# Forward pass of a two-layer modulated transformer with attention and expert retrieval

A Trainium2 kernel in Tile, and a series of changes to it. Each change is traced through the code, then its result is given.

The kernel runs two layers of `mixer` and `peer`, then two layers of `ffn` and `mixer2`, on one core, with weights streamed from HBM by `nc.sync.dma_start` and split into high and low float32r parts for three-term matmuls. `mixer` runs latent attention, a Fourier branch and a 31-tap convolution, whose outputs are gated by `zg` tiles kept in a ring of `ring` slots that the two `st["wukv"]` tiles share. Modulation vectors come from the generator `mods()`: each `next` issues one quarter of an `adaln` group, four steps complete a group of four columns, and `fill` and `need` count those steps in `filled`. `interleave` mixes a main generator with a filler by declared cost, so Python issue order decides which value a later read sees. Semaphores and slot waits are derived from tile accesses; `ad` has a PSUM bank of its own beside the up to seven that `banks` hands out.

## The inputs

The reference program's inputs, by name, type and shape:

~~~text
x: float32 [1, 256, 1024]
c: float32 [1, 1024]
ctx: float32 [1, 256, 1024]
c_ctx: float32 [1024]
w_mod: float32 [2, 1024, 6144]
b_mod: float32 [2, 6144]
g_norm1: float32 [2, 1024]
w_in: float32 [2, 1024, 4256]
g_ckv: float32 [2, 128]
w_ukv: float32 [2, 128, 1024]
g_cq: float32 [2, 256]
w_uq: float32 [2, 256, 768]
g_qn: float32 [2, 96]
g_kn: float32 [2, 96]
w_dw: float32 [2, 31, 1, 256]
b_dw: float32 [2, 256]
g_cln: float32 [2, 256]
b_cln: float32 [2, 256]
wb_attn: float32 [2, 512, 1024]
wb_fnet: float32 [2, 256, 1024]
wb_conv: float32 [2, 256, 1024]
w_out: float32 [2, 1024, 1024]
g_norm2: float32 [2, 1024]
w_query: float32 [2, 1024, 1024]
sub_keys: float32 [2, 8, 2, 128, 64]
u_tab: float32 [2, 16384, 1024]
v_tab: float32 [2, 16384, 1024]
c_2: float32 [1, 1024]
rel_bias_2: float32 [32, 16]
ada_w_2: float32 [2, 1024, 9216]
ada_b_2: float32 [2, 9216]
norm_pre_2: float32 [2, 3, 1024]
norm_post_2: float32 [2, 3, 1024]
ffn_w_gate_2: float32 [2, 2, 1024, 2816]
ffn_w_up_2: float32 [2, 2, 1024, 2816]
ffn_w_down_2: float32 [2, 2, 2816, 1024]
mix_w_in_2: float32 [2, 1024, 2304]
mix_b_in_2: float32 [2, 2304]
mix_w_out_2: float32 [2, 1024, 1024]
attn_sinks_2: float32 [2, 8]
group_gain_2: float32 [2, 1024]
~~~

## The kernel

This version passes the check below. Parts that the changes do not touch are left out, as marked.

~~~python
import math
from contextlib import ExitStack, contextmanager
import numpy as np
import concourse.bass as bass
import concourse.bacc as bacc
import concourse.tile as tile
from concourse import mybir
from concourse.bass_utils import run_bass_kernel_spmd
F32 = mybir.dt.float32
F32R = mybir.dt.float32r
U32 = mybir.dt.uint32
I32 = mybir.dt.int32
AF = mybir.ActivationFunctionType
OP = mybir.AluOpType
AX = mybir.AxisListType
PSUM = bass.MemoryType.PSUM
DRAM = bass.MemoryType.DRAM
P = 128
D = 1024
T = 256
L = 2
EPS = 1e-6
NH = 8
QKH = 96
DFF = 2816
NF = DFF // P
NEG = -1e30
LOW = -3.0e38
STAIR = [16 // (i + 1) for i in range(16)]
NCAND = sum(STAIR)
SHIFT = 383
def _layout(parts):
    off, o = {}, 0
    for name, n in parts:
        off[name] = (o, o + n)
        o += n
    return off, o
VOFF, NV = _layout(
# ... lines 39 to 47 left out
COFF, NC = _layout(
# ... lines 49 to 53 left out
NCR = COFF["cs"][0]
def _constants():
    c = np.zeros((P, NC), np.float32)
    def put(name, a):
        a = np.asarray(a, np.float32)
        c[: a.shape[0], COFF[name][0] : COFF[name][0] + a.shape[1]] = a
# ... lines 60 to 65 left out
    col = np.tile(np.arange(64, dtype=np.float32), rows)
# ... lines 67 to 69 left out
    sgn = np.tile(np.concatenate([-np.ones(8), np.ones(8)]), 2)
# ... lines 71 to 93 left out
def _blocks(w, cols=None):
    k, m = w.shape
    return w.reshape(k // P, P, m // P, P).transpose(2, 1, 0, 3)
def _pieces(w):
    k, m = w.shape
    return np.ascontiguousarray(
        w.reshape(k // P, P, m // P, P).transpose(2, 0, 1, 3).reshape(-1, 8, P, P).transpose(0, 2, 1, 3)
    )
def _col(v):
    return np.asarray(v).reshape(-1, P).T
def prepare(i):
# ... lines 105 to 110 left out
    def put(name, v):
        vecs[:, VOFF[name][0] : VOFF[name][1]] = v
# ... lines 113 to 141 left out
    def mod(w):
        n = w.shape[1] // 512
        w = w.reshape(2, 4, P, n, 2, T).transpose(3, 4, 0, 2, 1, 5)
        return np.ascontiguousarray(w).reshape(n * 4, P, 8, P)
# ... lines 146 to 181 left out
    return {k: np.ascontiguousarray(v) for k, v in a.items()}
def interleave(main, filler, ratio, drain=False):
    owed = 0.0
    for cost in main:
        owed += cost * ratio
        while owed > 0:
            c = next(filler, None)
            if c is None:
                owed = -1e18
                break
            owed -= c
    if drain:
        for _ in filler:
            pass
def cols_of(s):
    return slice(s * T, s * T + T)
class Kernel:
    def __init__(self, tc, A, out, ctx, stop=None):
        self.tc, self.nc, self.A, self.out, self.ctx, self.stop = tc, tc.nc, A, out, ctx, stop
        self.n = 0
        self.filler, self.filled = iter(()), 0
    def fill(self, n):
        for _ in range(n):
            self.filled += 1
            next(self.filler, None)
    def need(self, n):
        self.fill(max(0, n - self.filled))
    def uid(self, s):
        self.n += 1
        return f"{s}_{self.n}"
    def pool(self, name, bufs=1, **k):
        return self.tc.tile_pool(name=name, bufs=bufs, reuse_waits="tile", **k)
    def t(self, pool, shape, tag, dt=F32, bufs=None):
        return pool.tile(shape, dt, name=self.uid(tag), tag=tag, bufs=bufs)
    def ps(self, tag):
        if tag == "ad":
            return self.t(self.psum0, [P, 512], tag, bufs=1)
        return self.t(self.psum, [P, 512], tag, bufs=self.psb[tag])
    @contextmanager
    def banks(self, **psb):
        with self.pool(self.uid("psum"), space=PSUM) as self.psum:
            self.psb = psb
            yield
    @contextmanager
    def more_weights(self, n, raw):
        with self.pool(self.uid("wq")) as wq:
            keep = self.slots
            self.slots = {k: self.slots[k] + [wq] * c for k, c in (("raw", raw), ("wh", n), ("wl", n))}
            yield
            self.slots = keep
    def wt(self, tag):
        pools = self.slots[tag]
        i = self.turn.get(tag, 0)
        self.turn[tag] = i + 1
        pool = pools[i % len(pools)]
        return self.t(pool, [P, 8, P], tag, F32 if tag == "raw" else F32R, bufs=pools.count(pool))
    def v(self, name):
        a, b = VOFF[name]
        return self.vecs[:, a:b]
    def c(self, name):
        a, b = COFF[name]
        return self.consts[:, a:b]
    def cload(self, tile_, name, n=1):
        a = COFF[name][0]
        self.nc.sync.dma_start(tile_, self.A["consts"][:, a : a + tile_.shape[1]])
    def setup(self):
        nc, A = self.nc, self.A
        e = self.ctx.enter_context
        self.cp = e(self.pool("cp"))
        self.sm = e(self.pool("sm"))
        wq = e(self.pool("wq"))
        self.turn = {}
# ... lines 254 to 271 left out
        nc.vector.memset(self.nhalf, -0.5)
        th = self.t(self.sm, [P, 8, 3], "cth")
        nc.scalar.activation(th, ct, AF.Tanh, scale=0.5)
        sl = self.t(self.sm, [P, 8, 3], "csl")
        nc.vector.scalar_tensor_tensor(sl, th, 1.0, ct, op0=OP.add, op1=OP.mult)
        self.cpad = []
# ... lines 278 to 284 left out
    def split(self, src, h, l):
        self.nc.scalar.activation(h, src, AF.Copy)
        self.nc.vector.tensor_sub(l, src, h.bitcast(F32))
    def raw(self, ap):
        r = self.wt("raw")
        self.nc.sync.dma_start(r, ap)
        return r
    def piece(self, ap):
        r = self.raw(ap)
        h = self.wt("wh")
        l = self.wt("wl")
        self.split(r, h, l)
        return h, l
    def stream(self, name, first):
        state = {}
        def get(blk):
            p = blk // 8
            if p not in state:
                for q in [q for q in state if q < p - 4]:
                    del state[q]
                state[p] = self.piece(self.A[name][first + p])
            h, l = state[p]
            return h[:, blk % 8], l[:, blk % 8]
        return get
    def mm3(self, out, wh, wl, xh, xl, start, stop):
        mm = self.nc.tensor.matmul
        mm(out, wh, xh, start=start, stop=False)
        mm(out, wh, xl, start=False, stop=False)
        mm(out, wl, xh, start=False, stop=stop)
    def linear(self, get, nk, ms, rhs, evac, n=T, lead=1):
        ms = list(ms)
        xh, xl = rhs
        for grp in [ms[:lead]] + [[m] for m in ms[lead:]]:
            pss = [self.ps("mm") for _ in grp]
            for k in range(nk):
                for m, ps in zip(grp, pss):
                    wh, wl = get(m * nk + k)
                    self.mm3(ps[:, :n], wh, wl, xh(k)[:, :n], xl(k)[:, :n], k == 0, k == nk - 1)
            for m, ps in zip(grp, pss):
                evac(m, ps[:, :n])
    def adaln(self, name, first, groups, mod, cpad, bias, ns):
        nc = self.nc
        for g in groups:
            pm = self.ps("ad")
            for q in range(4):
                ch, kh = q // 2, q % 2
                r = self.raw(self.A[name][4 * (first + g) + q])
                rv = r.rearrange("p (a b) c -> p a (b c)", a=4)
                for j in range(4):
                    nc.tensor.matmul(
                        pm[32 * j : 32 * j + 32, ch * T : (ch + 1) * T], cpad[:, 4 * kh + j, :], rv[:, j, :],
                        start=kh == 0, stop=kh == 1, tile_position=(0, 32 * j),
                    )
                if q < 3:
                    yield 1.0
            part = self.t(self.sm, [P, 4, P], "adap")
            nc.scalar.activation(part.rearrange("p a b -> p (a b)"), pm, AF.Copy)
            pt = self.ps("ad")
            ptv = pt.rearrange("p (a b) -> p a b", a=4)
            for m in range(4):
                nc.tensor.transpose(ptv[:, m, :], part[:, m, :], self.ident)
            red = self.t(self.sm, [P, 4, 2], "adar")
            nc.vector.tensor_reduce(
                red[:, :, 0:ns], ptv.rearrange("p m (j c) -> p m c j", j=4)[:, :, 0:ns, :], axis=AX.X, op=OP.add
            )
            nc.vector.tensor_tensor(
                mod[:, 4 * g : 4 * g + 4, :],
                red[:, :, 0:ns],
                bias[:, 4 * g : 4 * g + 4].unsqueeze(2).to_broadcast([P, 4, ns]),
                op=OP.add,
            )
            yield 1.0
    def gains(self, mod, s, g, gv, tag):
        o = self.t(self.sm, [P, 8], tag)
        self.nc.vector.scalar_tensor_tensor(o, mod[:, 8 * g : 8 * g + 8, s], 1.0, gv, op0=OP.add, op1=OP.mult)
        return o
    def square_add(self, acc, ap, first, scale=1.0):
        nc = self.nc
        if first:
            nc.scalar.activation(acc, ap, AF.Square, scale=scale)
        else:
            sq = self.t(self.sm, [P, T], "sq", bufs=3)
            nc.scalar.activation(sq, ap, AF.Square, scale=scale)
            nc.vector.tensor_tensor(acc, acc, sq, op=OP.add)
    def track(self, d, s):
        cols = slice(s * T, s * T + T)
        self.square_add(self.ssq[:, cols], self.xt[:, d, cols], d == 0)
    def token_sums(self, accs, tag="sc"):
        ps = self.ps(tag)
        for i, (acc, one) in enumerate(accs):
            for j in range(2):
                o = (2 * i + j) * P
                self.nc.tensor.matmul(ps[:, o : o + P], acc[:, j * P : j * P + P], one, start=True, stop=True)
        return ps.rearrange("p (a j c) -> p a j c", j=2, c=P)[:, : len(accs), :, 0]
    def pow_half(self, x):
        r = self.t(self.sm, [P, 2], "dgr", bufs=4)
        self.nc.gpsimd.tensor_tensor(r, x, self.nhalf[:, 0:2], op=OP.pow)
        return r
    def spread(self, r, n, tag="sc"):
        nc = self.nc
        dm = self.t(self.sm, [P, 2, P], "dm", bufs=1)
        rb = self.ps(tag)
        for i in range(2):
# ... lines 388 to 390 left out
    def rstd(self, acc, n, keep=None, tag="sc"):
        nc = self.nc
        v = self.token_sums([(acc, self.ones)], tag)[:, 0]
        if keep is not None:
            nc.vector.tensor_copy(keep, v)
        dg = self.t(self.sm, [P, 2], "dg", bufs=2)
        nc.vector.tensor_scalar(dg, v, n * EPS, None, op0=OP.add)
        return self.spread(self.pow_half(dg), n, tag)
    def rms(self, aps, n, tag="sc"):
        acc = self.t(self.sm, [P, T], "rms", bufs=1)
        for j, ap in enumerate(aps):
            self.square_add(acc, ap, j == 0)
        return self.rstd(acc, n, tag=tag)
    def scaled_split(self, x, rb, a, sh, h, l):
        nc = self.nc
        u = self.t(self.sm, [P, T], "nu", bufs=3)
        nc.vector.scalar_tensor_tensor(u, x, a, rb, op0=OP.mult, op1=OP.mult)
        if sh is None:
            nc.scalar.activation(h, u, AF.Copy)
            nc.vector.tensor_sub(l, u, h.bitcast(F32))
        else:
            nc.scalar.activation(h, u, AF.Identity, bias=sh)
            nc.vector.scalar_tensor_tensor(l, u, sh, h.bitcast(F32), op0=OP.add, op1=OP.subtract)
    def norm_mod(self, parts):
        rbs = [self.rstd(self.ssq[:, p[0]], D) for p in parts]
        for d in range(8):
            for rb, (cols, a, sh, h, l) in zip(rbs, parts):
                self.scaled_split(self.xt[:, d, cols], rb, a[:, d : d + 1], sh[:, d : d + 1], h(d), l(d))
    def rope(self, z, tt, n):
        nc = self.nc
        cos = self.c("cos")[:, tt * 32 : tt * 32 + 32]
        sin = self.c("sin")[:, tt * 32 : tt * 32 + 32]
        tmp = self.t(self.sm, [P, T], "nu", bufs=3)[:, : n * 32].rearrange("p (n c) -> p n c", c=32)
        zv = z.rearrange("p n (g b e) -> p n g b e", g=2, b=2)
        tv = tmp.rearrange("p n (g b e) -> p n g b e", g=2, b=2)
# ... lines 426 to 433 left out
    def transpose_heads(self, src, dst, scale):
        nc = self.nc
        for h0 in (0, 4):
# ... lines 437 to 440 left out
            if h0 == 0:
                nc.scalar.activation(dst(h0), src_v, AF.Copy, scale=scale[:QKH])
            else:
                nc.vector.tensor_scalar(dst(h0), src_v, scale[:QKH], None, op0=OP.mult)
    def kv_part(self, l, s, st):
# ... lines 446 to 450 left out
        for tt in range(2):
# ... lines 452 to 454 left out
            nc.tensor.transpose(pt[:, 0:32], krT[:, tt * P : (tt + 1) * P], self.ident[:32, :32])
            nc.scalar.activation(kr[:, 0, :], pt[:, 0:32], AF.Copy)
            ssr = self.t(ap, [P, 2], "ssr", bufs=2)
            j32 = self.t(ap, [P, 32], "j32", bufs=1)
# ... lines 459 to 491 left out
    def q_part(self, l, s, st):
        nc, ap = self.nc, self.ap
        cq = [st["cq"][:, j, cols_of(s)] for j in range(2)]
        rb = self.rms(cq, 256, "nm")
        wuq = [self.wt("raw").rearrange("p a b -> p (a b)")[:, 0:768] for _ in range(2)]
        for j in range(2):
            nc.sync.dma_start(wuq[j], self.A["wuq"][l][:, j])
        for j in range(2):
            nc.vector.scalar_tensor_tensor(
                cq[j], cq[j], self.v(f"gcq{l}")[:, j : j + 1], rb, op0=OP.mult, op1=OP.mult
            )
        qT = st["qT"] = self.t(ap, [P, 8, T], "qT", bufs=1)
        for tt in range(2):
            q = self.t(ap, [P, 8, QKH], "kt", bufs=2)
            ss = self.t(ap, [P, 8], "ss", bufs=2)
            for half in range(2):
                sq = self.t(ap, [P, 512], "p", bufs=3)[:, 0:384].rearrange("p (h c) -> p h c", h=4)
                pq = self.ps("sc")
                for j in range(2):
                    nc.tensor.matmul(
                        pq[:, :384], cq[j][:, tt * P : (tt + 1) * P], wuq[j][:, half * 384 : half * 384 + 384],
                        start=j == 0, stop=j == 1,
                    )
                hh = slice(4 * half, 4 * half + 4)
                pv = pq[:, :384].rearrange("p (h c) -> p h c", h=4)
                nc.scalar.activation(sq, pv, AF.Square)
                nc.vector.tensor_reduce(ss[:, hh], sq, axis=AX.X, op=OP.add)
                nc.scalar.activation(q[:, hh, :], pv, AF.Copy)
            nc.vector.tensor_scalar(ss, ss, 1.0 / QKH, EPS, op0=OP.mult, op1=OP.add)
            rq = self.t(ap, [P, 8], "rk", bufs=2)
            nc.gpsimd.tensor_tensor(rq, ss, self.nhalf[:, 0:8], op=OP.pow)
            nc.vector.tensor_tensor(q, q, rq.unsqueeze(2).to_broadcast([P, 8, QKH]), op=OP.mult)
            qr = q[:, :, 64:96]
            nc.vector.tensor_tensor(qr, qr, self.gqk[:, 0, :].unsqueeze(1).to_broadcast([P, 8, 32]), op=OP.mult)
            if s == 0:
                self.rope(qr, tt, 8)
            self.transpose_heads(q, lambda h0: qT[:QKH, h0 : h0 + 4, tt * P : (tt + 1) * P], self.v(f"gq{l}"))
    def attention(self, l, s, st):
        nc, ap = self.nc, self.ap
        qT = st["qT"]
        kts = [0, 1, 2, 3] if s == 0 else [2, 3]
        nk = len(kts) * P
        k0 = kts[0] * P
        scale = QKH ** -0.5
        ao = [t[:, :, cols_of(s)] for t in st["ao"]]
        for hp in range(4):
            po = self.ps("nm")
            for h in (2 * hp, 2 * hp + 1):
                o0 = 64 * (h % 2)
                for qt in range(2):
                    sc = self.ps("sc")
                    nc.tensor.matmul(
                        sc[:, :nk], qT[:QKH, h, qt * P : (qt + 1) * P], self.kT[:QKH, h, k0 : k0 + nk], start=True, stop=True
                    )
                    p = self.softmax(ap, sc[:, :nk], nk, scale)
                    pt = self.ps("tr")
                    for j in range(len(kts)):
                        nc.tensor.transpose(pt[:, j * P : (j + 1) * P], p[:, j * P : (j + 1) * P], self.ident)
                    pT = self.t(ap, [P, 512], "pT", bufs=2)
                    nc.scalar.activation(pT[:, :nk], pt[:, :nk], AF.Copy)
                    for j, kt in enumerate(kts):
                        nc.tensor.matmul(
                            po[o0 : o0 + 64, qt * P : (qt + 1) * P], self.vsb[:, kt, h, :], pT[:, j * P : (j + 1) * P],
                            start=j == 0, stop=j == len(kts) - 1,
                        )
                    yield 1.0 + nk / 512
            self.split2(po[:, :T], ao[0][:, hp], ao[1][:, hp])
    def split2(self, src, h, l):
        self.nc.scalar.activation(h, src, AF.Copy)
        self.nc.vector.tensor_sub(l, src, h.bitcast(F32))
    def softmax(self, pool, sc, nk, scale):
        nc = self.nc
        mx = self.t(self.sm, [P, 4], "mx", bufs=4)
        nc.vector.reduce_max(mx[:, 0:1], sc, axis=AX.X)
        nc.vector.tensor_scalar(mx[:, 1:2], mx[:, 0:1], -scale, None, op0=OP.mult)
# ... lines 567 to 571 left out
    def fnet(self, l, s, st):
        nc = self.nc
        zf = st["zf"][:, :, cols_of(s)]
        cs = self.t(self.sm, [P, T], "nu", bufs=3)
        self.cload(cs, "cs")
        ctn = self.wt("raw").rearrange("p a b -> p (a b)")
# ... lines 578 to 580 left out
        for cc in range(2):
            for tt in range(2):
                pz = self.ps("sc")
                nc.tensor.matmul(pz[:, :T], zf[:, cc, tt * P : (tt + 1) * P], cs, start=True, stop=True)
                nc.scalar.activation(ab[:, tt, cc, :], pz[:, :T], AF.Copy)
        fh, fl = st["f"]
        for cc in range(2):
# ... lines 588 to 595 left out
    def conv(self, l, st, n):
# ... lines 597 to 601 left out
        for cc in range(2):
# ... lines 603 to 605 left out
            )
        yield 1.3
        for k in range(1, 31):
            for cc in range(2):
# ... lines 610 to 612 left out
                )
            yield 1.3
    def conv_norm(self, l, st, n):
        nc = self.nc
        acc = st["acc"]
        pm = self.ps("sc")
        for cc in range(2):
            nc.tensor.matmul(pm[:, :n], self.ones, acc[:, cc], start=cc == 0, stop=cc == 1)
        for cc in range(2):
            nc.vector.scalar_tensor_tensor(
                acc[:, cc], pm[:, :n], -1.0 / 256, acc[:, cc], op0=OP.mult, op1=OP.add
            )
        for s in range(n // T):
            cols = cols_of(s)
            rb = self.rms([acc[:, 0, cols], acc[:, 1, cols]], 256)
            for cc in range(2):
                g, b = self.v(f"gcln{l}")[:, cc : cc + 1], self.v(f"bcln{l}")[:, cc : cc + 1]
                y = self.t(self.sm, [P, T], "nu", bufs=3)
                nc.vector.scalar_tensor_tensor(y, acc[:, cc, cols], g, rb, op0=OP.mult, op1=OP.mult)
                nc.vector.tensor_scalar(y, y, b, None, op0=OP.add)
                th = self.t(self.sm, [P, T], "sq", bufs=3)
                nc.scalar.activation(th, y, AF.Tanh, scale=0.5)
                nc.vector.scalar_tensor_tensor(acc[:, cc, cols], th, 1.0, y, op0=OP.add, op1=OP.mult)
    def mixer(self, l):
        nc = self.nc
        streams = (1, 0) if l == 0 else (0,)
        n = T * len(streams)
        ring = 6 if l == 0 else 12
        mod = self.mod1[l]
        st = {}
        with ExitStack() as es:
            mp = self.mp = es.enter_context(self.pool(f"mp{l}"))
            hs = self.t(mp, [P, 2, 8, 512], "hs", F32R)
            rhs = (lambda k: hs[:, 0, k], lambda k: hs[:, 1, k])
            st["ao"] = [self.t(mp, [P, 4, n], f"ao{j}", F32R) for j in range(2)]
            st["f"] = [self.t(mp, [P, 2, n], f"f{j}", F32R) for j in range(2)]
            zg = {}
            win = self.stream("win", 33 * l)
            gates = iter(range(24))
            def gate(i):
                def e(m, ps):
                    z = zg[i] = self.t(mp, [P, 512], "zg", bufs=ring)[:, :n]
                    nc.scalar.activation(z, ps, AF.Tanh, scale=0.5)
                self.linear(win, 8, [9 + i], rhs, e, n=n)
            with self.banks(mm=2, sc=2, tr=2, nm=1), self.pool(f"ap{l}") as ap:
                self.ap = ap
                self.gqk = self.t(ap, [P, 2, 32], "gqk")
                nc.sync.dma_start(self.gqk, self.A["gqk"][l].partition_broadcast(P))
                self.kT = self.t(ap, [P, 8, 512], "kT")
                self.vsb = self.t(ap, [P, 4, 8, 64], "vsb")
                parts = []
                for s in (1, 0):
# ... lines 665 to 676 left out
                def e1(m, ps):
                    j = (m - 1) % 2
                    if m == 0:
                        nc.scalar.activation(st["ckv"], ps, AF.Copy)
                    elif m < 3:
                        nc.scalar.activation(st["cq"][:, j], ps, AF.Copy)
                    elif m < 5:
                        nc.scalar.activation(st["zf"][:, j], ps, AF.Copy)
                    elif m < 7:
                        nc.scalar.activation(tg[:, j, :n], ps, AF.Tanh, scale=0.5)
                        nc.vector.tensor_scalar(tg[:, j, :n], tg[:, j, :n], 0.5, 0.5, op0=OP.mult, op1=OP.add)
                    else:
                        nc.vector.tensor_tensor(
                            u[:, j, :, 15 : 15 + T], ps.rearrange("p (s t) -> p s t", t=T),
                            tg[:, j, :n].rearrange("p (s t) -> p s t", t=T), op=OP.mult,
                        )
                if l == 0:
                    self.linear(win, 8, range(2), rhs, e1, n=n, lead=2)
                else:
                    self.linear(win, 8, [0], rhs, e1, n=512)
                kr = self.wt("raw")[:, :, 0:32]
                nc.sync.dma_start(kr, self.A["wkr"][l])
                krh, krl = self.wt("wh")[:, :, 0:32], self.wt("wl")[:, :, 0:32]
                self.split(kr, krh, krl)
                pk = self.ps("mm")
                for k in range(8):
                    self.mm3(pk[:32], krh[:, k], krl[:, k], rhs[0](k), rhs[1](k), k == 0, k == 7)
                nc.scalar.activation(st["krT"], pk[:32], AF.Copy)
                if l == 1:
                    self.linear(win, 8, [1], rhs, e1, n=n)
                self.linear(win, 8, range(2, 9), rhs, e1, n=n)
                st["wukv"] = [self.t(mp, [P, 512], "zg", bufs=ring) for _ in range(2)]
                for j, w in enumerate(st["wukv"]):
                    nc.sync.dma_start(w, self.A["wukv"][l][:, 512 * j : 512 * j + 512])
                def main():
                    self.q_part(l, streams[0], st)
                    yield 6.0
                    for s in (1, 0):
                        self.kv_part(l, s, st)
                        yield 6.0
                    for s in streams:
                        if s != streams[0]:
                            self.q_part(l, s, st)
                            for _ in cg:
                                pass
                            self.conv_norm(l, st, n)
                            yield 6.0
                        for x in self.attention(l, s, st):
                            for _ in range(c):
                                next(cg, None)
                            yield x
                g, f, c = self.rate["gate", l]
                cg = self.conv(l, st, n)
                def rest():
                    for i in range(ring):
                        if i == ring // 2:
                            for s in streams:
                                self.fnet(l, s, st)
                                yield 4.0
                        gate(next(gates))
                        yield n / 100
                        for j in range(g):
                            self.fill(1)
                            yield 0.6
                interleave(main(), rest(), self.ratio[l], drain=True)
                for _ in cg:
                    pass
                if len(streams) == 1:
                    self.conv_norm(l, st, n)
            with self.banks(mm=4, sc=3), self.pool(f"op{l}") as op:
                m = self.t(op, [P, 2, 8, n], "m", F32R)
                v = [self.t(op, [P, 2, n], f"v{j}", F32R) for j in range(2)]
                for cc in range(2):
                    y, h, lo = st["acc"][:, cc], v[0][:, cc], v[1][:, cc]
                    nc.scalar.activation(h, y, AF.Copy, scale=0.5)
                    nc.vector.scalar_tensor_tensor(lo, y, 0.5, h.bitcast(F32), op0=OP.mult, op1=OP.subtract)
                wb = self.stream("wb", 8 * l)
                for d in range(8):
                    acc = None
                    for b, (act, k0, nk) in enumerate(((st["ao"], 0, 4), (st["f"], 4, 2), (v, 6, 2))):
                        ps = self.ps("mm")[:, :n]
                        for k in range(nk):
                            wh, wl = wb(d * 8 + k0 + k)
                            self.mm3(ps, wh, wl, act[0][:, k], act[1][:, k], k == 0, k == nk - 1)
                        t = self.t(op, [P, n], "gt" if b == 0 else "gu", bufs=2)
                        nc.vector.scalar_tensor_tensor(t, zg[3 * d + b], 1.0, ps, op0=OP.add, op1=OP.mult)
                        if acc is None:
                            acc = t
                        else:
                            nc.vector.tensor_tensor(acc, acc, t, op=OP.add)
                    nc.scalar.activation(m[:, 0, d], acc, AF.Copy, scale=0.5)
                    nc.vector.scalar_tensor_tensor(
                        m[:, 1, d], acc, 0.5, m[:, 0, d].bitcast(F32), op0=OP.mult, op1=OP.subtract
                    )
                    self.fill(f)
                    for _ in range(3):
                        i = next(gates, None)
                        if i is not None:
                            gate(i)
                def e3(d, ps):
                    for s in range(len(streams)):
                        x = self.xt[:, d, cols_of(s)]
                        nc.vector.scalar_tensor_tensor(
                            x, ps[:, cols_of(s)], mod[:, 16 + d, s : s + 1], x, op0=OP.mult, op1=OP.add
                        )
                        self.track(d, s)
                if l == 0:
                    self.need(24)
                self.linear(self.stream("wout", 8 * l), 8, range(8), (lambda k: m[:, 0, k], lambda k: m[:, 1, k]), e3, n=n)
    ratio = (1.0, 2.2)
    rate = {("gate", 0): (10, 0, 2), ("gate", 1): (3, 0, 2), ("u", 0): 0, ("u", 1): 0, ("v", 0): 2, ("v", 1): 0, "ffn": 1, "out": 2}
    def topk(self, l, tt, tp, qT, sk, gd):
        nc = self.nc
        cols = slice(tt * P, (tt + 1) * P)
        s = self.t(tp, [P, 16, P], "s", bufs=1)
        for hp in range(4):
            ps = self.ps("sc")
            for j in range(2):
                nc.tensor.matmul(
                    ps[:, j * 256 : (j + 1) * 256], qT[:, 2 * hp + j, cols], sk[:, 2 * hp + j, :], start=True, stop=True
                )
            nc.scalar.activation(s[:, 4 * hp : 4 * hp + 4, :], ps.rearrange("p (a b) -> p a b", a=4), AF.Copy)
        yield 1.0
        top = self.t(tp, [P, 16, 16], "top", bufs=1)
        idx = self.t(tp, [P, 16, 16], "idx", U32, bufs=1)
        for i in range(16):
            nc.vector.max(top[:, i, 0:8], s[:, i, :])
            nc.vector.max_index(idx[:, i, 0:8], top[:, i, 0:8], s[:, i, :])
            nc.vector.match_replace(s[:, i, :], top[:, i, 0:8], s[:, i, :], LOW)
            nc.vector.max(top[:, i, 8:16], s[:, i, :])
            nc.vector.max_index(idx[:, i, 8:16], top[:, i, 8:16], s[:, i, :])
            yield 1.1
        ix = self.t(tp, [P, 16, 16], "ix", bufs=1)
        nc.vector.tensor_copy(ix, idx)
        ixh = self.t(tp, [P, 8, 16], "ixh", bufs=1)
# ... lines 812 to 826 left out
        for i, n, w, o in runs:
            for dst, a, b in ((cand, tv[:, :, 0, :], tv[:, :, 1, :]), (eid, ixh, iv[:, :, 1, :])):
# ... lines 829 to 832 left out
                )
        yield 4.0
        best = self.t(tp, [P, 8, 16], "best", bufs=1)
        pos = self.t(tp, [P, 8, 16], "pos", U32, bufs=1)
        for h in range(8):
# ... lines 838 to 842 left out
            nc.vector.max_index(pos[:, h, 8:16], best[:, h, 8:16], c)
            yield 0.7
        gate = self.t(tp, [P, 8, 16], "gate", bufs=1)
        nc.vector.tensor_tensor(gate, best, best[:, :, 0:1].to_broadcast([P, 8, 16]), op=OP.subtract)
        nc.scalar.activation(gate, gate, AF.Exp)
        z = self.t(tp, [P, 8], "gz", bufs=1)
        nc.vector.tensor_reduce(z, gate, axis=AX.X, op=OP.add)
        nc.vector.reciprocal(z, z)
        nc.vector.tensor_tensor(gate, gate, z.unsqueeze(2).to_broadcast([P, 8, 16]), op=OP.mult)
        pf = self.t(tp, [P, 8, 16], "pf", bufs=1)
        nc.vector.tensor_copy(pf, pos)
        sel = self.t(tp, [P, 8, 16], "sel", bufs=1)
        for h in range(8):
            for k in range(16):
# ... lines 857 to 861 left out
                if k % 4 == 3:
                    yield 0.75
        si = self.t(tp, [P, P], "si", I32, bufs=1)
        nc.vector.tensor_copy(si, sel.rearrange("p h k -> p (h k)"))
# ... lines 866 to 873 left out
        pt = self.ps("sc")
        for n, a in enumerate((fi, fj, gate.rearrange("p h k -> p (h k)"))):
            nc.tensor.transpose(pt[:, n * P : (n + 1) * P], a, self.ident)
        ijg = self.t(tp, [P, 4, P], "ijg", bufs=1)
        nc.scalar.activation(ijg[:, 0:3].rearrange("p a b -> p (a b)"), pt[:, 0:384], AF.Copy)
        nc.scalar.activation(ijg[:, 3], pt[:, 256:384], AF.Copy, scale=-1.0)
        yield 2.0
        iota = self.c("iota")
        for g in range(4):
            stg = self.t(tp, [P, P, 32], "stg", bufs=2)
            for q in range(8):
# ... lines 885 to 892 left out
                for j in range(4):
                    t = t0 + j
                    if j < self.on_act[l]:
# ... lines 896 to 898 left out
                        )
                    else:
                        nc.vector.tensor_scalar(
                            ob[:, j], iota, ijg[:, 1, t : t + 1], ijg[:, 2, t : t + 1], op0=OP.is_equal, op1=OP.mult
                        )
                    nc.tensor.matmul(pg[:, j * P : (j + 1) * P], oa[:, j], ob[:, j], start=True, stop=True)
                nc.scalar.activation(
                    stg[:, :, q * 4 : q * 4 + 4], pg.rearrange("p (t b) -> p b t", t=4), AF.Copy
                )
                yield 1.7
# ... lines 909 to 935 left out
                def eq(m, ps):
                    nc.scalar.activation(qT[:, m], ps, AF.Copy)
# ... lines 938 to 942 left out
                        def eu(m, ps, j=j):
                            nc.scalar.activation(a4[:, j], ps, AF.Gelu_apprx_tanh)
                        self.linear(ust, 8, [b0 + j], rhs, eu, n=nt)
                        yield a4
                def tk():
                    for tt in range(nt // P):
                        yield from self.topk(l, tt, tp, qT, sk, gd)
# ... lines 950 to 1011 left out
    def scales(self, l, j):
        mod = self.mod2[l]
        a = self.gains(mod, 0, 3 * j + 1, self.v(f"npre{l}")[:, 8 * j : 8 * j + 8], "ga0")
        return a, mod[:, 24 * j : 24 * j + 8, 0]
    def hidden(self):
        h = self.h = self.t(self.bp, [P, 2, 8, T], "h", F32R, bufs=1)
        self.rhs = (lambda k: h[:, 0, k], lambda k: h[:, 1, k])
        return h
# ... lines 1020 to 1048 left out
    def junction(self, st, nxt):
# ... lines 1050 to 1072 left out
        for d in range(8):
# ... lines 1074 to 1079 left out
            else:
                nc.sync.dma_start(self.out[:, d], x)
    def ffn(self, l, j, nxt):
        nc = self.nc
        with self.banks(mm=4, sc=3), self.pool(f"fp{l}{j}") as fp:
            ah = self.t(fp, [P, NF, T], "ah", F32R)
            al = self.t(fp, [P, NF, T], "al", F32R)
            gu = self.stream("wgu", (2 * l + j) * 2 * NF)
            sg = {}
            def e(m, ps):
                if m % 2 == 0:
                    sg["t"] = self.t(fp, [P, T], "sg", bufs=2)
                    nc.scalar.activation(sg["t"], ps, AF.Silu)
                else:
                    t, k = sg["t"], m // 2
                    nc.vector.tensor_tensor(t, ps, t, op=OP.mult)
                    nc.scalar.activation(ah[:, k], t, AF.Copy)
                    nc.vector.tensor_sub(al[:, k], t, ah[:, k].bitcast(F32))
                    self.fill(self.rate["ffn"])
                if m == 12 and l == 0 and j == 0:
                    self.bias_read()
            self.linear(gu, 8, range(2 * NF), self.rhs, e, lead=4)
            st = self.out_begin(l, 2 * j, True)
            self.linear(
                self.stream("wdn", (2 * l + j) * NF), NF, range(8), (lambda k: ah[:, k], lambda k: al[:, k]),
                lambda d, ps: self.out_evac(st, d, ps, nxt is None),
            )
            self.junction(st, nxt)
# ... lines 1108 to 1134 left out
    def att2(self, l, xp, grp, qT, vs, o, sink):
        nc = self.nc
        scale = 64 ** -0.5
        for ch in range(4 * grp, 4 * grp + 4):
            kc = ch // 2 if ch < 4 else ch - 2
            po = self.ps("po")
            for qt in range(2):
                nk = P if qt == 0 else T
                sc = self.ps("sc")
                nc.tensor.matmul(
# ... lines 1145 to 1151 left out
                )
                mx = self.t(self.sm, [P, 10], "mx2", bufs=4)
                nc.vector.reduce_max(mx[:, 0:2], p[:, :, 0:nk], axis=AX.X)
                if grp == 0:
# ... lines 1156 to 1165 left out
                nc.vector.reciprocal(mx[:, 8:10], mx[:, 4:6])
                nc.scalar.activation(p[:, 0, 0:nk], p[:, 0, 0:nk], AF.Copy, scale=mx[:, 8:9])
                nc.vector.tensor_scalar(p[:, 1, 0:nk], p[:, 1, 0:nk], mx[:, 9:10], None, op0=OP.mult)
                nkt = nk // P
# ... lines 1170 to 1174 left out
                pT = self.t(xp, [P, 4, P], "pT2", bufs=2)
                nc.scalar.activation(pT.rearrange("p a b -> p (a b)")[:, : 2 * nk], pt[:, : 2 * nk], AF.Copy)
                for j in range(2):
                    if ch < 4:
                        vcol = vs[:, :, 0, 64 * (ch // 2) : 64 * (ch // 2) + 64]
                    else:
                        vcol = vs[:, :, ch - 3, 64 * j : 64 * j + 64]
                    for kt in range(nkt):
# ... lines 1183 to 1185 left out
                        )
                yield 2.0
            nc.vector.tensor_copy(o[:, ch], po[:, :T])
    def mixer2(self, l, nxt):
        nc = self.nc
        with self.banks(mm=2, sc=2, tr=2, po=1), self.pool(f"xp{l}") as xp:
# ... lines 1192 to 1198 left out
            def e(m, ps):
                b = bin_[:, m : m + 1]
                if m < 4 or 7 <= m < 11:
                    nc.scalar.activation(qT[:, m if m < 4 else m - 3], ps, AF.Identity, bias=b)
                elif m < 6 or 11 <= m < 15:
                    c = m - 4 if m < 6 else m - 9
                    for j in range(2):
                        sl = slice(64 * j, 64 * j + 64)
                        nc.vector.tensor_scalar(self.kbd[sl, c, j, :], ps[sl, :], b[sl, :], None, op0=OP.add)
                else:
                    c = 0 if m == 6 else m - 14
                    nc.scalar.activation(vT[:, c], ps, AF.Identity, bias=b)
                    pt = self.ps("tr")
# ... lines 1212 to 1214 left out
            def proj():
                for c in range(4):
                    for m in (7 + c, 11 + c, 15 + c):
                        self.linear(win, 8, [m], self.rhs, e)
                        yield 2.6
            self.linear(win, 8, range(7), self.rhs, e, lead=2)
            o = self.t(xp, [P, 8, T], "o2")
# ... lines 1222 to 1224 left out
            def norm(grp):
                chs = range(4 * grp, 4 * grp + 4)
                rb = self.rms([o[:, c] for c in chs], 512)
                for ch in chs:
                    self.scaled_split(o[:, ch], rb, self.v(f"gg{l}")[:, ch : ch + 1], None, yh[:, ch], yl[:, ch])
            st = self.out_begin(l, 1, False)
            y1 = st["y"]
            def first():
                get = self.stream("wmo", 8 * l)
                for d in range(8):
                    self.linear(get, 4, [d], rhs[0], lambda d, ps: nc.scalar.activation(y1[:, d], ps, AF.Copy))
                    self.fill(self.rate["out"])
                    yield 1.6
            pieces = proj()
            interleave(self.att2(l, xp, 0, qT, vs, o, sink), pieces, 1.3)
            norm(0)
            interleave(self.att2(l, xp, 1, qT, vs, o, sink), pieces, 2.6)
            norm(1)
            for _ in first():
                pass
            def e2(d, ps):
                nc.vector.tensor_tensor(y1[:, d], y1[:, d], ps, op=OP.add)
                self.out_evac(st, d, y1[:, d], False)
            self.linear(self.stream("wmo", 8 * l + 4), 4, range(8), rhs[1], e2, lead=2)
            self.junction(st, nxt)
    def dump(self):
        for d in range(8):
            self.nc.sync.dma_start(self.out[:, d], self.xt[:, d, 0 : self.out.shape[2]])
    def run(self):
        self.setup()
        def mods():
            for l in range(L):
                groups = (2, 3, 0, 1, *range(4, 12)) if l == 0 else range(12)
                yield from self.adaln("wmod", 12 * l, groups, self.mod1[l], self.cpad[0], self.v(f"b_mod{l}"), 2)
            for l in range(L):
                yield from self.adaln("ada", 18 * l, range(18), self.mod2[l], self.cpad[1], self.v(f"ada_b{l}"), 1)
        self.filler = mods()
        self.need(8)
        for s in (1, 0):
            cols = slice(s * T, s * T + T)
            self.nc.sync.dma_start(self.xt[:, :, cols], self.A["xt"][:, :, cols])
            for d in range(8):
                self.track(d, s)
            if s == 1:
                self.need(16)
        self.mixer(0)
        self.need(48)
        if self.stop == "mix0":
            return self.dump()
        self.peer(0, 3.7)
        self.need(96)
        if self.stop == "peer0":
            return self.dump()
        self.mixer(1)
        if self.stop == "mix1":
            return self.dump()
        self.peer(1, 1.5)
        self.need(168)
        if self.stop == "peer1":
            return self.dump()
        with self.more_weights(3, 1), self.pool("bp") as bp:
            self.bp = bp
            with self.banks(sc=2):
                self.enter(0, 0)
            self.ffn(0, 0, (0, 1))
            self.mixer2(0, (0, 2))
            self.ffn(0, 1, (1, 0))
            self.need(240)
            self.ffn(1, 0, (1, 1))
            self.mixer2(1, (1, 2))
            self.ffn(1, 1, None)
def build(arrays, stop=None):
    nc = bacc.Bacc("TRN2", target_bir_lowering=False, num_devices=1)
    A = {
        n: nc.dram_tensor(f"in_{n}", a.shape, mybir.dt.from_np(a.dtype), kind="ExternalInput").ap()
        for n, a in arrays.items()
    }
    out = nc.dram_tensor("out_0", (P, 8, T if stop is None else 512), F32, kind="ExternalOutput").ap()
    with tile.TileContext(nc) as tc, ExitStack() as ctx:
        Kernel(tc, A, out, ctx, stop).run()
    return nc
def kernel(**inputs):
    arrays = prepare(inputs)
    nc = build(arrays)
    r = run_bass_kernel_spmd(nc, [{f"in_{n}": a for n, a in arrays.items()}], core_ids=[0])
    y = np.asarray(r.results[0]["out_0"])
    return np.ascontiguousarray(y.transpose(2, 1, 0).reshape(1, T, D))
~~~

## The check

Each version is built for the chip and then run in the instruction-level simulator with its race detector on. The run must end, and the outputs must be finite and agree with the reference within bounds. A version can fail by a data race (a PSUM bank conflict among them), a semaphore race, a deadlock, NaN or inf, wrong values, a read of memory that it has not written, or a refusal by the build. The simulator fills memory that was never written with NaN and refuses most reads of bytes that still belong to an earlier tile. Tile gives a tile its slot at its first write; tiles of one tag take their slots in the order in which the code first writes them, while other ready work may be reordered; a deadlock over slots is found when the kernel is built.

## Change 1, to the kernel above

~~~diff
--- before.py
+++ after.py
@@ -717,8 +717,6 @@
                     for s in streams:
                         if s != streams[0]:
                             self.q_part(l, s, st)
-                            for _ in cg:
-                                pass
                             self.conv_norm(l, st, n)
                             yield 6.0
                         for x in self.attention(l, s, st):
@@ -783,8 +781,8 @@
                 if l == 0:
                     self.need(24)
                 self.linear(self.stream("wout", 8 * l), 8, range(8), (lambda k: m[:, 0, k], lambda k: m[:, 1, k]), e3, n=n)
-    ratio = (1.0, 2.2)
-    rate = {("gate", 0): (10, 0, 2), ("gate", 1): (3, 0, 2), ("u", 0): 0, ("u", 1): 0, ("v", 0): 2, ("v", 1): 0, "ffn": 1, "out": 2}
+    ratio = (1.0, 1.6)
+    rate = {("gate", 0): (6, 0, 2), ("gate", 1): (3, 0, 2), ("u", 0): 0, ("u", 1): 0, ("v", 0): 2, ("v", 1): 0, "ffn": 1, "out": 2}
     def topk(self, l, tt, tp, qT, sk, gd):
         nc = self.nc
         cols = slice(tt * P, (tt + 1) * P)
~~~

The change removes the loop that exhausts `cg` before `conv_norm` in the two-stream case, lowers the second `ratio` from 2.2 to 1.6, and lowers the layer-0 `gate` fill count from 10 to 6. Two things are to be checked: whether `conv` has applied every tap to `st["acc"]` before `conv_norm` reads it, and whether the groups of `mod1[0]` that `e3` reads are written first.

`conv` yields once after tap 0 and once for each `k in range(1, 31)`, so 31 calls of `next` issue every tap. `attention` yields once per `hp`, `h` and `qt`, which is 4 × 2 × 2 = 16 times. For each yield `main()` runs `for _ in range(c)`, and the new tuple `(6, 0, 2)` keeps `c` at 2. Stream 1 makes 32 calls before the loop reaches stream 0 and its `conv_norm`, so the removed loop had no tap left to issue. Layer 1 makes 32 calls too and keeps its loop after `interleave`.

`e3` reads `mod[:, 16 + d, s : s + 1]`, columns 16 to 23, written by groups 4 and 5. These stand fifth and sixth in `(2, 3, 0, 1, *range(4, 12))`, so at four steps a group they end with step 24. `need(16)` comes before `mixer(0)`, and `rest()` adds 6 × 6 = 36 steps, all issued because `drain=True`. The count is 52 before `e3`. The new `ratio` shifts only the interleaving of layer 1, whose `main()` and `rest()` still run out. Cheaper gates in layer 0 are issued earlier, but gate 4, the first to reuse a `st["wukv"]` slot, comes after 4 × 8.72 + 8.0 = 42.88 of filler cost, while 12.0 has been granted when the second `kv_part` is issued.

Verdict: it passes the check.

Result: the version passed the check.

## Change 2, to the kernel above

~~~diff
--- before.py
+++ after.py
@@ -335,10 +335,10 @@
                         pm[32 * j : 32 * j + 32, ch * T : (ch + 1) * T], cpad[:, 4 * kh + j, :], rv[:, j, :],
                         start=kh == 0, stop=kh == 1, tile_position=(0, 32 * j),
                     )
-                if q < 3:
-                    yield 1.0
-            part = self.t(self.sm, [P, 4, P], "adap")
-            nc.scalar.activation(part.rearrange("p a b -> p (a b)"), pm, AF.Copy)
+                if q == 3:
+                    part = self.t(self.sm, [P, 4, P], "adap")
+                    nc.scalar.activation(part.rearrange("p a b -> p (a b)"), pm, AF.Copy)
+                yield 1.0
             pt = self.ps("ad")
             ptv = pt.rearrange("p (a b) -> p a b", a=4)
             for m in range(4):
~~~

The change moves the copy of `pm` into `part` ahead of a new yield after the fourth quarter, so `adaln` yields five times per group. Two things are to be checked: whether the counts passed to `need` still complete each group of `mod1` and `mod2` before its first reader, and whether `pm` is fully accumulated and copied out before `pt` takes the `ad` slot.

Every quarter now ends in `yield 1.0`, and the write of `mod[:, 4 * g : 4 * g + 4, :]` comes in a fifth step. `mods()` takes layer 0's groups as 2, 3, 0, 1, then 4 onward. By `need(16)` fifteen steps have finished groups 2, 3 and 0; the sixteenth issues only the first quarter of group 1. Columns 4 to 7 of `mod1[0]` have no writer yet.

`mixer(0)` starts at that count, and its next `self.fill(1)` sits in `rest()`, which starts only in `interleave`. Before that, `hs` must be normalised for `self.linear(win, 8, range(2), rhs, e1, n=n, lead=2)`. `norm_mod` reads eight gain columns and eight shift columns; `e3` owns 16 to 23, so these are 0 to 15. With the shift in the first eight, as in `scales`, at `d` = 4 the operand `sh[:, d : d + 1]` falls on a column of group 1.

`ad` has one slot, and the copy of `pm` is issued after the fourth quarter's matmuls and before `pt`, so that place holds. The modulation read before its write does not.

Verdict: it reads memory that it has not written, or goes out of bounds.

Result: the version read memory that it had not written, or went out of bounds.

~~~text
RuntimeError: Attempt to read data for sbuf tensor mod1_0_13_93 (id: 18) accessed memory that's uninitialized
~~~

## Change 3, to the kernel above

~~~diff
--- before.py
+++ after.py
@@ -637,7 +637,7 @@
         nc = self.nc
         streams = (1, 0) if l == 0 else (0,)
         n = T * len(streams)
-        ring = 6 if l == 0 else 12
+        ring = 6 if l == 0 else 7
         mod = self.mod1[l]
         st = {}
         with ExitStack() as es:
@@ -717,8 +717,6 @@
                     for s in streams:
                         if s != streams[0]:
                             self.q_part(l, s, st)
-                            for _ in cg:
-                                pass
                             self.conv_norm(l, st, n)
                             yield 6.0
                         for x in self.attention(l, s, st):
@@ -739,8 +737,6 @@
                             self.fill(1)
                             yield 0.6
                 interleave(main(), rest(), self.ratio[l], drain=True)
-                for _ in cg:
-                    pass
                 if len(streams) == 1:
                     self.conv_norm(l, st, n)
             with self.banks(mm=4, sc=3), self.pool(f"op{l}") as op:
~~~

The change cuts the layer-1 `zg` ring from 12 to 7 and removes both loops that run `cg` to its end. Two things are to be checked: whether the calls to `next(cg, None)` during `attention` finish `conv` before `conv_norm` in both layers, and whether every gate that takes a slot from `st["wukv"]` or an earlier `zg` tile can wait for its last reader without deadlock.

`conv` needs 31 calls of `next`: one for tap 0 and one for each `k in range(1, 31)`. `attention` yields 4 × 2 × 2 = 16 times, and `c` is 2 in both layers. Layer 0 makes 32 calls during stream 1, before stream 0 reaches `conv_norm`. Layer 1 makes 32 inside `main()`, which `interleave` exhausts before its `conv_norm`.

In layer 1 the seven slots go to two `st["wukv"]` tiles and gates 0 to 4. At ratio 2.2 each main yield of 6.0 grants 13.2; a gate with its fills costs 4.36 and `fnet` 4.0, so gate 5 is issued between the two `kv_part` calls and gate 6 after them. Gate 5's activation waits until `st["wukv"]` is released. Meanwhile it holds one of two `mm` banks, and its matmuls need no `zg` slot, so the second `kv_part` can be scheduled ahead and free the slot.

Later, iteration `d` reads `zg[3 * d + b]` before gates 7+3d to 9+3d are issued. They reuse slots of gates 3d to 3d+2, already read. No circle closes.

Verdict: it passes the check.

Result: the version passed the check.

## Change 4, to the kernel above

~~~diff
--- before.py
+++ after.py
@@ -1279,7 +1279,7 @@
         if self.stop == "mix1":
             return self.dump()
         self.peer(1, 1.5)
-        self.need(168)
+        self.need(210)
         if self.stop == "peer1":
             return self.dump()
         with self.more_weights(3, 1), self.pool("bp") as bp:
~~~

The change raises the filler count required after `peer(1, 1.5)` from 168 to 210, so more `adaln` steps are emitted before `more_weights` and `bp` open. Two things are to be checked: whether a group of `mod2[1]` left part-way keeps its `pm` in the `ad` bank until later steps finish it, and whether the earlier `raw` loads leave the slot rotation in `wt` sound.

At four steps a group, `mod1` takes 96 steps and `mod2[0]` ends at step 168. The 42 further steps finish ten groups of `mod2[1]` and leave the next after `q` = 0 and 1, so `pm[:, 0:256]` is complete in every quadrant. `pm` lies in `self.psum0`, outside the pools that `banks` opens and closes, and the printed code requests it in this one generator alone. The next `self.fill(self.rate["ffn"])` issues `q` = 2 into columns 256 to 511. Its `start` covers the same bank, but the Trainium skill's PSUM page states that the first matmul of a group clears the written bits, not the data. The finished half survives until the copy to `part`.

Each step's `r` is read by its four matmuls before the yield, so the suspended group needs no `raw` tile. `wt` chooses `pools[i % len(pools)]` and passes `bufs=pools.count(pool)`; a larger `turn` when `more_weights` extends the list only changes which pool comes next. Later fills pass step 240, where `next(self.filler, None)` issues nothing. No `mod2` write has moved later, so each still precedes its readers.

Verdict: it passes the check.

Result: the version passed the check.

## Change 5, on top of change 3

~~~diff
--- before.py
+++ after.py
@@ -779,8 +779,8 @@
                 if l == 0:
                     self.need(24)
                 self.linear(self.stream("wout", 8 * l), 8, range(8), (lambda k: m[:, 0, k], lambda k: m[:, 1, k]), e3, n=n)
-    ratio = (1.0, 2.2)
-    rate = {("gate", 0): (10, 0, 2), ("gate", 1): (3, 0, 2), ("u", 0): 0, ("u", 1): 0, ("v", 0): 2, ("v", 1): 0, "ffn": 1, "out": 2}
+    ratio = (1.0, 1.6)
+    rate = {("gate", 0): (8, 0, 1), ("gate", 1): (3, 0, 2), ("u", 0): 0, ("u", 1): 0, ("v", 0): 1, ("v", 1): 0, "ffn": 1, "out": 2}
     def topk(self, l, tt, tp, qT, sk, gd):
         nc = self.nc
         cols = slice(tt * P, (tt + 1) * P)
~~~

The change lowers the second `ratio` to 1.6, the layer-0 `gate` fills from 10 to 8, the layer-0 `conv` steps per attention yield from 2 to 1, and the layer-0 `v` rate to 1. Two things are to be checked: whether `need` still completes each `mod1` group before its reader, and whether all taps of `conv` are in `st["acc"]` when `conv_norm` runs.

Four steps still complete a group. `need(16)` finishes groups 2, 3, 0 and 1 before `mixer(0)`, and `rest()` then adds 6 × 8 = 48, so the count is 64 before `e3`, which needs the 24 steps that end groups 4 and 5. All twelve groups of `mod1[0]` end at 48, and even at the lower `v` rate the count reaches the 96 that `need(96)` asks for before `mixer(1)`. This place holds.

`conv` needs 31 calls of `next` for its 31 taps. The version it starts from has no loop that exhausts `cg`, so the calls in `main()` are all there are. In layer 0 the third number of `(8, 0, 1)` sets `c` to 1, and stream 1's `attention` yields 4 × 2 × 2 = 16 times. Taps 0 to 15 are issued; then stream 0 enters `conv_norm`.

It centres, scales and overwrites `acc` for all 512 columns from 16 of 31 taps. Stream 0's 16 yields then add taps 16 to 30 onto that normalised result, which becomes `v`. Every access is ordered and written, so nothing stops, but the convolution branch is wrong for both streams.

Verdict: it gives wrong values.

Result: the version gave wrong values.

~~~text
output 0 (1, 256, 1024): relative error 9.897e-01 (under 2e-2 is asked for); farthest at (0, 184, 608): 23.862773895263672 for -12.487195014953613
~~~
